# PE-side waits before the token gather of the expert pipeline

A Trainium2 kernel in raw Bass, reviewed for correctness before it was run.

## The reference

~~~python
import math
import jax, jax.numpy as jnp
from jax import lax
import numpy as np
D_MODEL = 1024
BATCH = 1
SEQ = 512
DEPTH = 1
SSD_HEADDIM = 64
SSD_HEADS = 24
SSD_INNER = SSD_HEADS * SSD_HEADDIM
SSD_GROUPS = 4
SSD_STATE = 128
SSD_CONV = 5
SSD_CHUNK = 128
SSD_BC = 2 * SSD_GROUPS * SSD_STATE
XBC_DIM = SSD_INNER + SSD_BC
S5_GROUP = 16
S5_WIDTH = 768
S5_GROUPS = S5_WIDTH // S5_GROUP
S5_STATE = 64
N_BRANCHES = 2
IN_COLS = SSD_INNER + XBC_DIM + 2 * SSD_HEADS + S5_WIDTH + N_BRANCHES * D_MODEL
SPLITS = (SSD_INNER, SSD_INNER + XBC_DIM, SSD_INNER + XBC_DIM + 2 * SSD_HEADS,
          SSD_INNER + XBC_DIM + 2 * SSD_HEADS + S5_WIDTH)
N_EXPERTS = 16
EXPERT_FF = 2816
CAPACITY_FACTOR = 2
DEEPNORM_ALPHA = (2.0 * DEPTH) ** 0.25
DEEPNORM_BETA = (8.0 * DEPTH) ** -0.25
LN_EPS = 1e-5
RMS_EPS = 1e-5
F32 = jnp.float32
kernel_name = "hybrid_ssd_s5_ec_moe_deepnorm"
def _layer_norm(x, g, b):
    xf = x.astype(F32)
    mu = jnp.mean(xf, -1, keepdims=True)
    var = jnp.mean(jnp.square(xf - mu), -1, keepdims=True)
    return ((xf - mu) * lax.rsqrt(var + LN_EPS) * g.astype(F32) + b.astype(F32)).astype(x.dtype)
def _dwconv_centred(x, w, b):
    k = w.shape[0]
    y = lax.conv_general_dilated(x, w[:, None, :].astype(x.dtype), window_strides=(1,),
                                 padding=[(k // 2, k // 2)],
                                 dimension_numbers=('NWC', 'WIO', 'NWC'),
                                 feature_group_count=x.shape[-1])
    return y + b.astype(x.dtype)
def _ssd_scan(xh, dt, a, bm, cm):
    bsz, l, h, p = xh.shape
    g, n = bm.shape[-2:]
    hg = h // g
    q = SSD_CHUNK
    c = l // q
    xdt = (xh.astype(F32) * dt[..., None]).reshape(bsz, c, q, g, hg, p)
    bc = bm.astype(F32).reshape(bsz, c, q, g, n)
    cc = cm.astype(F32).reshape(bsz, c, q, g, n)
    cs = jnp.cumsum((dt * a).reshape(bsz, c, q, g, hg), axis=2)
    seg = cs[:, :, :, None] - cs[:, :, None, :]
    mask = jnp.tril(jnp.ones((q, q), bool))[None, None, :, :, None, None]
    decay = jnp.where(mask, jnp.exp(jnp.where(mask, seg, 0.0)), 0.0)
    cb = jnp.einsum('bcqgn,bcsgn->bcqsg', cc, bc)
    wts = cb[..., None] * decay
    y_diag = jnp.einsum('bcqsgh,bcsghp->bcqghp', wts, xdt)
    last = cs[:, :, -1:]
    xw = xdt * jnp.exp(last - cs)[..., None]
    states = jnp.einsum('bcsgn,bcsghp->bcghpn', bc, xw)
    chunk_decay = jnp.exp(last[:, :, 0])
    def step(carry, inp):
        st, dec = inp
        return carry * dec[..., None, None] + st, carry
    init = jnp.zeros((bsz, g, hg, p, n), F32)
    _, prev = lax.scan(step, init, (jnp.moveaxis(states, 1, 0), jnp.moveaxis(chunk_decay, 1, 0)))
    prev = jnp.moveaxis(prev, 0, 1)
    y_off = jnp.einsum('bcqgn,bcghpn->bcqghp', cc, prev) * jnp.exp(cs)[..., None]
    return (y_diag + y_off).reshape(bsz, l, h, p)
def _ssd_branch(z, xbc, dt_raw, conv_w, conv_b, a_log_f, a_log_b, dt_bias_f, dt_bias_b,
                d_skip, norm_g, w_out):
    bsz, l, _ = z.shape
    xbc = jax.nn.silu(_dwconv_centred(xbc, conv_w, conv_b))
    xs, bm, cm = jnp.split(xbc, [SSD_INNER, SSD_INNER + SSD_BC // 2], axis=-1)
    xh = xs.reshape(bsz, l, SSD_HEADS, SSD_HEADDIM)
    bm = bm.reshape(bsz, l, SSD_GROUPS, SSD_STATE)
    cm = cm.reshape(bsz, l, SSD_GROUPS, SSD_STATE)
    dt_f_raw, dt_b_raw = jnp.split(dt_raw.astype(F32), 2, axis=-1)
    dt_f = jax.nn.softplus(dt_f_raw + dt_bias_f.astype(F32))
    dt_b = jax.nn.softplus(dt_b_raw + dt_bias_b.astype(F32))
    a_f = -jnp.exp(a_log_f.astype(F32))
    a_b = -jnp.exp(a_log_b.astype(F32))
    flip = lambda t: jnp.flip(t, axis=1)
    y_f = _ssd_scan(xh, dt_f, a_f, bm, cm)
    y_b = flip(_ssd_scan(flip(xh), flip(dt_b), a_b, flip(bm), flip(cm)))
    y = y_f + y_b + xh.astype(F32) * d_skip.astype(F32)[:, None]
    y = y.reshape(bsz, l, SSD_INNER) * jax.nn.silu(z.astype(F32))
    y = y.reshape(bsz, l, SSD_GROUPS, SSD_INNER // SSD_GROUPS)
    y = y * lax.rsqrt(jnp.mean(y * y, -1, keepdims=True) + RMS_EPS)
    y = y.reshape(bsz, l, SSD_INNER) * norm_g.astype(F32)
    return y.astype(z.dtype) @ w_out
def _s5_direction(ug, a_re, a_im, log_step, b_re, b_im):
    lam = lax.complex(a_re.astype(F32), a_im.astype(F32))
    step = jnp.exp(log_step.astype(F32))[:, None]
    a_bar = jnp.exp(lam * step)
    b_bar = ((a_bar - 1.0) / lam)[..., None] * lax.complex(b_re.astype(F32), b_im.astype(F32))
    bu = jnp.einsum('blgk,gpk->blgp', ug.astype(F32).astype(jnp.complex64), b_bar)
    a_seq = jnp.broadcast_to(a_bar, (1, ug.shape[1]) + a_bar.shape)
    def combine(e1, e2):
        a1, b1 = e1
        a2, b2 = e2
        return a2 * a1, a2 * b1 + b2
    _, states = lax.associative_scan(combine, (a_seq, bu), axis=1)
    return states
def _s5_branch(u, a_re_f, a_im_f, log_step_f, a_re_b, a_im_b, log_step_b,
               b_re, b_im, c_re, c_im, d_skip, w_glu_a, w_glu_b):
    bsz, l, _ = u.shape
    ug = u.reshape(bsz, l, S5_GROUPS, S5_GROUP)
    s_f = _s5_direction(ug, a_re_f, a_im_f, log_step_f, b_re, b_im)
    s_b = jnp.flip(_s5_direction(jnp.flip(ug, 1), a_re_b, a_im_b, log_step_b, b_re, b_im), 1)
    c = lax.complex(c_re.astype(F32), c_im.astype(F32))
    y = jnp.real(jnp.einsum('blgp,gkp->blgk', s_f + s_b, c)).reshape(bsz, l, S5_WIDTH)
    y = y + u.astype(F32) * d_skip.astype(F32)
    y = jax.nn.gelu(y).astype(u.dtype)
    return (y @ w_glu_a) * jax.nn.sigmoid(y @ w_glu_b)
def _expert_choice_ffn(x, w_router, w_e1, w_e3, w_e2):
    bsz, n, d = x.shape
    cap = CAPACITY_FACTOR * n // N_EXPERTS
    aff = jax.nn.softmax((x @ w_router).astype(F32), axis=-1)
    gate, idx = lax.top_k(jnp.swapaxes(aff, 1, 2), cap)
    xin = jax.vmap(lambda xb, ib: xb[ib])(x, idx)
    hid = jax.nn.silu(jnp.einsum('becd,edf->becf', xin, w_e1)) * jnp.einsum('becd,edf->becf', xin, w_e3)
    y = jnp.einsum('becf,efd->becd', hid, w_e2) * gate[..., None].astype(x.dtype)
    flat_idx = (idx + (jnp.arange(bsz, dtype=idx.dtype) * n)[:, None, None]).reshape(-1)
    out = jax.ops.segment_sum(y.reshape(-1, d), flat_idx, num_segments=bsz * n)
    return out.reshape(bsz, n, d)
def _layer(h, w_in, conv_w, conv_b, ssd_a_log_f, ssd_a_log_b, ssd_dt_bias_f, ssd_dt_bias_b,
           ssd_d, ssd_norm_g, w_out_ssd, s5_a_re_f, s5_a_im_f, s5_log_step_f, s5_a_re_b,
           s5_a_im_b, s5_log_step_b, s5_b_re, s5_b_im, s5_c_re, s5_c_im, s5_d, w_glu_a, w_glu_b,
           w_o, ln1_g, ln1_b, w_router, w_e1, w_e3, w_e2, ln2_g, ln2_b):
    proj = h @ w_in
    z, xbc, dt_raw, u, gates = jnp.split(proj, SPLITS, axis=-1)
    y_a = _ssd_branch(z, xbc, dt_raw, conv_w, conv_b, ssd_a_log_f, ssd_a_log_b,
                      ssd_dt_bias_f, ssd_dt_bias_b, ssd_d, ssd_norm_g, w_out_ssd)
    y_b = _s5_branch(u, s5_a_re_f, s5_a_im_f, s5_log_step_f, s5_a_re_b, s5_a_im_b, s5_log_step_b,
                     s5_b_re, s5_b_im, s5_c_re, s5_c_im, s5_d, w_glu_a, w_glu_b)
    g_a, g_b = jnp.split(gates, 2, axis=-1)
    mix = jax.nn.sigmoid(g_a) * y_a + jax.nn.sigmoid(g_b) * y_b
    h = _layer_norm(DEEPNORM_ALPHA * h + mix @ w_o, ln1_g, ln1_b)
    h = _layer_norm(DEEPNORM_ALPHA * h + _expert_choice_ffn(h, w_router, w_e1, w_e3, w_e2), ln2_g, ln2_b)
    return h
def setup_inputs(seed: int = 0) -> dict:
    key = jax.random.key(seed)
    ks = iter(jax.random.split(key, 48))
    L_ = DEPTH
    def nrm(shape, scale):
        return jax.random.normal(next(ks), (L_,) + shape, F32) * scale
    def unif(shape, lo, hi):
        return jax.random.uniform(next(ks), (L_,) + shape, F32, lo, hi)
    def dt_bias():
        dt = jnp.exp(unif((SSD_HEADS,), math.log(1e-3), math.log(1e-1)))
        return dt + jnp.log(-jnp.expm1(-dt))
    a_im_base = jnp.pi * jnp.arange(S5_STATE, dtype=F32)
    inp = {}
    inp["x"] = jax.random.normal(next(ks), (BATCH, SEQ, D_MODEL), F32)
    inp["w_in"] = nrm((D_MODEL, IN_COLS), D_MODEL ** -0.5)
    inp["conv_w"] = nrm((SSD_CONV, XBC_DIM), SSD_CONV ** -0.5)
    inp["conv_b"] = nrm((XBC_DIM,), 0.01)
    inp["ssd_a_log_f"] = jnp.log(unif((SSD_HEADS,), 1.0, 16.0))
    inp["ssd_a_log_b"] = jnp.log(unif((SSD_HEADS,), 1.0, 16.0))
    inp["ssd_dt_bias_f"] = dt_bias()
    inp["ssd_dt_bias_b"] = dt_bias()
    inp["ssd_d"] = 1.0 + nrm((SSD_HEADS,), 0.1)
    inp["ssd_norm_g"] = 1.0 + nrm((SSD_INNER,), 0.02)
    inp["w_out_ssd"] = nrm((SSD_INNER, D_MODEL), SSD_INNER ** -0.5)
    inp["s5_a_re_f"] = -0.5 + nrm((S5_GROUPS, S5_STATE), 0.01)
    inp["s5_a_im_f"] = a_im_base + nrm((S5_GROUPS, S5_STATE), 0.01)
    inp["s5_log_step_f"] = unif((S5_GROUPS,), math.log(1e-3), math.log(1e-1))
    inp["s5_a_re_b"] = -0.5 + nrm((S5_GROUPS, S5_STATE), 0.01)
    inp["s5_a_im_b"] = a_im_base + nrm((S5_GROUPS, S5_STATE), 0.01)
    inp["s5_log_step_b"] = unif((S5_GROUPS,), math.log(1e-3), math.log(1e-1))
    inp["s5_b_re"] = nrm((S5_GROUPS, S5_STATE, S5_GROUP), (2 * S5_GROUP) ** -0.5)
    inp["s5_b_im"] = nrm((S5_GROUPS, S5_STATE, S5_GROUP), (2 * S5_GROUP) ** -0.5)
    inp["s5_c_re"] = nrm((S5_GROUPS, S5_GROUP, S5_STATE), S5_STATE ** -0.5)
    inp["s5_c_im"] = nrm((S5_GROUPS, S5_GROUP, S5_STATE), S5_STATE ** -0.5)
    inp["s5_d"] = nrm((S5_WIDTH,), 1.0)
    inp["w_glu_a"] = nrm((S5_WIDTH, D_MODEL), S5_WIDTH ** -0.5)
    inp["w_glu_b"] = nrm((S5_WIDTH, D_MODEL), S5_WIDTH ** -0.5)
    inp["w_o"] = nrm((D_MODEL, D_MODEL), DEEPNORM_BETA * D_MODEL ** -0.5)
    inp["ln1_g"] = 1.0 + nrm((D_MODEL,), 0.02)
    inp["ln1_b"] = nrm((D_MODEL,), 0.02)
    inp["w_router"] = nrm((D_MODEL, N_EXPERTS), D_MODEL ** -0.5)
    inp["w_e1"] = nrm((N_EXPERTS, D_MODEL, EXPERT_FF), D_MODEL ** -0.5)
    inp["w_e3"] = nrm((N_EXPERTS, D_MODEL, EXPERT_FF), D_MODEL ** -0.5)
    inp["w_e2"] = nrm((N_EXPERTS, EXPERT_FF, D_MODEL), DEEPNORM_BETA * EXPERT_FF ** -0.5)
    inp["ln2_g"] = 1.0 + nrm((D_MODEL,), 0.02)
    inp["ln2_b"] = nrm((D_MODEL,), 0.02)
    return inp
def reference(x, w_in, conv_w, conv_b, ssd_a_log_f, ssd_a_log_b, ssd_dt_bias_f, ssd_dt_bias_b,
              ssd_d, ssd_norm_g, w_out_ssd, s5_a_re_f, s5_a_im_f, s5_log_step_f, s5_a_re_b,
              s5_a_im_b, s5_log_step_b, s5_b_re, s5_b_im, s5_c_re, s5_c_im, s5_d, w_glu_a, w_glu_b,
              w_o, ln1_g, ln1_b, w_router, w_e1, w_e3, w_e2, ln2_g, ln2_b):
    h = x
    for i in range(DEPTH):
        h = _layer(h, w_in[i], conv_w[i], conv_b[i], ssd_a_log_f[i], ssd_a_log_b[i],
                   ssd_dt_bias_f[i], ssd_dt_bias_b[i], ssd_d[i], ssd_norm_g[i], w_out_ssd[i],
                   s5_a_re_f[i], s5_a_im_f[i], s5_log_step_f[i], s5_a_re_b[i], s5_a_im_b[i],
                   s5_log_step_b[i], s5_b_re[i], s5_b_im[i], s5_c_re[i], s5_c_im[i], s5_d[i],
                   w_glu_a[i], w_glu_b[i], w_o[i], ln1_g[i], ln1_b[i], w_router[i], w_e1[i],
                   w_e3[i], w_e2[i], ln2_g[i], ln2_b[i])
    return h
_drawn_inputs = setup_inputs
def setup_inputs(seed=0):
    import zlib
    import numpy as np
    out = dict(_drawn_inputs(seed))
    spreads = {}
    factors = {'conv_b': 8.0,
     'ssd_d': 3.826,
     'ssd_norm_g': 21.216,
     's5_a_re_f': 64.0,
     's5_a_im_f': 49.064,
     's5_log_step_f': 46.264,
     's5_a_re_b': 64.0,
     's5_a_im_b': 47.632,
     's5_log_step_b': 46.096,
     's5_b_re': 46.56,
     's5_b_im': 46.424,
     's5_c_re': 47.352,
     's5_c_im': 46.072,
     'ln1_b': 2.742,
     'ln2_g': 24.356,
     'ln2_b': 23.056,
     'w_glu_b': 18.232,
     's5_d': 2.925,
     'w_glu_a': 2.694}
    for name, (base, spread) in spreads.items():
        noise = np.random.default_rng([zlib.crc32(name.encode()), seed]).standard_normal(out[name].shape)
        drawn = base * np.exp(spread * noise) if base else spread * noise
        out[name] = __import__('jax').numpy.asarray(drawn.astype(out[name].dtype))
    for name, factor in factors.items():
        out[name] = (out[name] * factor).astype(out[name].dtype)
    return out
~~~

## The kernel before

This version deadlocked:

~~~text
DeadlockException: Deadlock detected!
simulate(): machine quiescent with 9 timeline(s) still parked — deadlock:
  core 0 I-10885: parked on SemWait { wait: SyncWait { sync_type: semaphore, id: 213, ant_name: Some("silu_half"), wait_mode: sem_ge_imm, wait_value: Some(7), wait_reg: None }, receive_overhead_ns: 11 }
  core 0 I-11219: parked on SemWait { wait: SyncWait { sync_type: semaphore, id: 96, ant_name: Some("barrier_Pool_Activation_PE_DVE_SP_gather"), wait_mode: sem_ge_imm, wait_value: Some(4), wait_reg: None }, receive_overhead_ns: 8 }
  core 0 I-3050: parked on SemWait { wait: SyncWait { sync_type: semaphore, id: 208, ant_name: Some("xin_ps"), wait_mode: sem_ge_imm, wait_value: Some(3), wait_reg: None }, receive_overhead_ns: 8 }
  core 0 I-3052: parked on DeviceAcquire { device: Engine { engine: Activation, component: WAIT_STAGE }, role: OTHER, parts: DeviceParts { mask: 65535, mode: 0 } }
  core 0 I-3054: parked on DeviceAcquire { device: Engine { engine: Activation, component: WAIT_STAGE }, role: OTHER, parts: DeviceParts { mask: 65535, mode: 0 } }
  core 0 I-3056: parked on DeviceAcquire { device: Engine { engine: Activation, component: WAIT_STAGE }, role: OTHER, parts: DeviceParts { mask: 65535, mode: 0 } }
  core 0 I-3058: parked on DeviceAcquire { device: Engine { engine: Activation, component: WAIT_STAGE }, role: OTHER, parts: DeviceParts { mask: 65535, mode: 0 } }
[cut]
~~~

Parts that the change does not touch are left out, as marked.

~~~python
from contextlib import ExitStack
import numpy as np
import concourse.bass as bass
from concourse import mybir
F32 = mybir.dt.float32
ALU = mybir.AluOpType
ACT = mybir.ActivationFunctionType
AX = mybir.AxisListType
P = 128
D_MODEL, SEQ = 1024, 512
KT = D_MODEL // P
TT = SEQ // P
HEADS, HEADDIM, GROUPS = 24, 64, 4
HG = HEADS // GROUPS
GI = HG * HEADDIM
INNER = HEADS * HEADDIM
XBC = INNER + 2 * GROUPS * P
CONV = 5
S5_W, S5_K, S5_P = 768, 16, 64
S5_G = S5_W // S5_K
GP = S5_G // 2
T = 4
NC = SEQ // T
PARAMS = 22
QB = 4
NQ = GP // QB
COL_Z, COL_XBC = 0, INNER
COL_DT = COL_XBC + XBC
COL_U = COL_DT + 2 * HEADS
COL_GA = COL_U + S5_W
COL_GB = COL_GA + D_MODEL
EXPERTS, FF = 16, 2816
CAP = 2 * SEQ // EXPERTS
CHUNKS = ((0, 1024), (1024, 1024), (2048, 768))
PAIRS = EXPERTS // 2
SLOTS, SLOT = 16, 2048
U_SLICES = (0, 1, 4, 6)
ALPHA = 2.0 ** 0.25
EPS = 1e-5
TWO_PI = 2 * np.pi
# ... lines 41 to 43 left out
ROUND = 12582912.0
PI_LIM = 3.1415925
# ... lines 46 to 96 left out
def encoder(nc, A, out):
    SL = weight_slices()
    GROUPS_E = expert_groups()
# ... lines 100 to 103 left out
    FIRST_GATE = 4
    FIRST_XBC = FIRST_GATE + 4
    FIRST_Z = FIRST_XBC + XBC // 512
    GATES = 4 * TT
    EARLY = 2
    gates_before = [EARLY] + [min(GATES, EARLY + 4 + 2 * q) for q in range(NQ)]
    FIRST_MIX = FIRST_Z + GROUPS
    NW = 2
    w_dram = {"w_in": A["w_in"][0], "w_out": A["w_out_ssd"][0], "glu_a": A["w_glu_a"][0],
              "glu_b": A["w_glu_b"][0], "w_o": A["w_o"][0]}
    u_dram = nc.dram_tensor("u_scratch", (S5_W, T, NC), F32, kind="Internal").ap()
    y_dram = nc.dram_tensor("y_scratch", (S5_W, T, NC), F32, kind="Internal").ap()
    g_dram = nc.dram_tensor("gate_scratch", (4, P, TT, 512), F32, kind="Internal").ap()
    toep_dram = nc.dram_tensor("toeplitz_scratch", (S5_W, (2 * T - 1) * S5_K), F32, kind="Internal").ap()
    with ExitStack() as ctx:
        WORDS = 53200
        arena = ctx.enter_context(nc.sbuf_tensor("arena", [P, WORDS], F32))
        ps = ctx.enter_context(nc.psum_tensor("ps", [P, 8, 512], F32))
        def sem(name):
            return ctx.enter_context(nc.semaphore(name))
        C = Space(arena, 0, 2300)
# ... lines 125 to 136 left out
        R = Space(arena, C0, W0)
# ... lines 138 to 141 left out
        S = Space(arena, R.at, W0)
        x_nat = S.take(TT, D_MODEL)
        vbd = x_nat.rearrange("p a b -> p (a b)").rearrange("p (n g d r c) -> p n g d r c", n=2, g=QB, d=2, r=2)
        U = S.take(GP, NC)
        M = S.take(GP, P)
# ... lines 147 to 158 left out
        LEVELS = 7
# ... lines 160 to 163 left out
        E = Space(arena, S.at, W0)
# ... lines 165 to 169 left out
        X = S.take(2, 2, 2, QB, NC)
# ... lines 171 to 173 left out
        Z_AHEAD = 2
        S = Space(arena, yT_at, W0)
# ... lines 176 to 191 left out
        S = Space(arena, S.at, W0)
        dmat, uf, emat, gmat = S.take(HG, P), S.take(HG, P), S.take(HG, P), S.take(2, HG, P)
        S = Space(arena, S2.at - 4 * SEQ, W0)
        rhs_f, rhs_b = S.take(HG, P), S.take(HG, P)
        S = Space(arena, mix_at, W0)
# ... lines 197 to 199 left out
        RING = 12 * 2048
        S = Space(arena, max(S.at, C0 + RING), W0)
# ... lines 202 to 215 left out
        S = Space(arena, C0 + RING, mix_end)
# ... lines 217 to 236 left out
        rexp_done aff_ready affT_ps affT_copied slotT_ready slot_ps slots_ready sel_ready xin_ps xin_copied
        selT_ps selT_copied up_ps silu_half hid_ready hidT_ps hidT_copied y_ps ye_copied sc_ps acc_added acc_init group_used ln2_var
        ln2_std ln2_ready out_stored""".split()
        sems = {n: sem(n) for n in names}
# ... lines 241 to 433 left out
        def _(act):
# ... lines 435 to 510 left out
            H = HEADS
# ... lines 512 to 650 left out
            def hidden_columns(p, ch):
                i, tiles = 3 * p + ch, CHUNKS[ch][1] // P
                for j in range(2):
                    act.wait_ge(s.hidT_ps, 2 * i + j + 1)
                    nt = min(4, tiles - 4 * j)
                    f(hidT[:, 4 * j:4 * j + nt, :].rearrange("p a b -> p (a b)"), ps[:, 6 + j, 0:P * nt], ACT.Copy).then_inc(s.hidT_copied, 1)
            def expert_rows(p):
                for j in range(2):
# ... lines 659 to 680 left out
        def _(pe):
# ... lines 682 to 742 left out
            H = HEADS
# ... lines 744 to 788 left out
                        r = mm(o, vbd[:, q % 2, g, k // 2, k % 2, :], X[:, q % 2, k // 2, k % 2, g, :], False, k == 3)
                r.then_inc(s.y5_ps, 1)
            pe.wait_ge(s.seg_exp, 1)
            pe.wait_ge(s.gate_copied, EARLY)
            for q in range(NQ):
                toeplitz(q)
                states(q)
                if q >= 1:
                    outputs(q - 1)
                for t in range(gates_before[q], gates_before[q + 1]):
                    if t >= gates_before[q] + 2:
                        pe.wait_ge(s.gate_copied, t - 1)
                    elif t % 2 == 0:
                        pe.wait_ge(s.toep_built, q + 1)
                    elif q >= 1:
                        pe.wait_ge(s.y5_copied, q)
                    gate(t, (4, 7)[t % 2])
            pe.wait_ge(s.F_read, 2 * NQ)
            for b in range(XBC // 512 + 1):
                if b < XBC // 512:
                    w = slice_wait()
                    for j in range(4):
                        i = 4 * b + j
                        if i == 2:
                            outputs(NQ - 1)
                        if i >= 2:
                            pe.wait_ge(s.xbc_raw, i - 1)
                        for k in range(KT):
                            r = mm(ps[:, i % 2, :], w[:, k, P * j:P * j + P], xT[:, k, :], k == 0, k == KT - 1)
                        r.then_inc(s.xbc_ps, 1)
                for j in range(4):
                    i = 4 * (b - 1) + j
                    if 0 <= i < 16:
                        pe.wait_ge(s.silu_done, i + 1)
                        if i >= 2:
                            pe.wait_ge(s.nat_copied, i - 1)
                        src = xc[:, j, :] if i < 12 else bT[:, i - 12, :]
                        for c in range(TT):
                            r = pe.transpose(ps[:, 2 + i % 2, P * c:P * c + P], src[:, P * c:P * c + P], ident)
                        r.then_inc(s.nat_ps, 1)
            def z_tile(g, c, w):
                t = g * TT + c
                if t >= 2:
                    pe.wait_ge(s.z_silu, t)
                for k in range(KT):
                    r = mm(ps[:, int(t == 1), 0:GI], xT[:, k, P * c:P * c + P], w[:, k, 0:GI], k == 0, k == KT - 1)
                r.then_inc(s.z_ps, 1)
            def added_states(g, j):
                for d, c in ((0, j), (1, TT - 1 - j)):
                    i = 6 * g + 2 * j + d
                    pe.wait_ge(s.xw_ready, i + 1)
                    if i >= 2:
                        pe.wait_ge(s.carried, i - 1)
                    mm(ps[:, 6 + d, 0:GI], bn[:, c, P * g:P * g + P], xw[:, d, :], True, True).then_inc(s.st_ps, 1)
            def scores_and_segments(i):
                g, c = divmod(i, TT)
                q = slice(P * c, P * c + P)
                if i >= 1:
                    pe.wait_ge(s.g_ready, i)
                mm(ps[:, 4, 0:P], bT[:, g, q], cT[:, g, q], True, True).then_inc(s.cb_ps, 1)
                pe.wait_ge(s.mats_ready, 2 * i + 1)
                if i >= 1:
                    pe.wait_ge(s.segm_exp, i)
                for a in range(2):
                    o = ps[:, 2 + a, 0:GI].rearrange("p (h q) -> p h q", h=3)
                    mm(o, m_gt, rhs_f[:, 3 * a:3 * a + 3, :], True, False)
                    r = mm(o, m_lt, rhs_b[:, 3 * a:3 * a + 3, :], False, True)
                r.then_inc(s.segm_ps, 1)
            def y_products(i):
                g, c = divmod(i, TT)
                q = slice(P * c, P * c + P)
                ahead = 2 * min(c, TT - 1) if g + 1 < GROUPS else 0
                pe.wait_ge(s.carried, 6 * (g + 1) + ahead)
                if i >= 1:
                    pe.wait_ge(s.y_read, i)
                if c >= 1:
                    mm(ps[:, 6, 0:GI], cT[:, g, q], st[:, g % 2, 0, c - 1, :], True, True)
                if c < TT - 1:
                    mm(ps[:, 7, 0:GI], cT[:, g, q], st[:, g % 2, 1, c, :], True, True)
                pe.wait_ge(s.g_ready, i + 1)
                for j in range(HG):
                    h0 = GI * g + HEADDIM * j
                    r = mm(ps[:, 5, HEADDIM * j:HEADDIM * j + HEADDIM], gmat[:, i % 2, j, :], xs[:, c, h0:h0 + HEADDIM], True, True)
                r.then_inc(s.yd_ps, 1)
            def y_transposed(i):
                pe.wait_ge(s.yn_ready, i + 1)
                if i >= 1:
                    pe.wait_ge(s.yt_copied, 3 * i)
                for j in range(3):
                    r = pe.transpose(ps[:, 1, P * j:P * (j + 1)], ty[:, 4, P * j:P * j + P], ident)
                r.then_inc(s.yt_ps, 1)
            w = slice_wait()
            pe.wait_ge(s.xbc_raw, 20)
            z_tile(0, 0, w)
            pe.wait_ge(s.silu_done, 17)
            pe.wait_ge(s.nat_copied, 16)
            scores_and_segments(0)
            pe.wait_ge(s.silu_done, 20)
            for j in range(TT - 1):
                added_states(0, j)
                if j + 1 < Z_AHEAD:
                    z_tile(0, j + 1, w)
            pe.wait_ge(s.z_silu, 2)
            for i in range(GROUPS * TT):
                g, c = divmod(i, TT)
                if i + 1 < GROUPS * TT:
                    scores_and_segments(i + 1)
                y_products(i)
                if i >= 1:
                    y_transposed(i - 1)
                if i + Z_AHEAD < GROUPS * TT:
                    if (i + Z_AHEAD) % TT == 0:
                        w = slice_wait()
                    z_tile(*divmod(i + Z_AHEAD, TT), w)
                if g + 1 < GROUPS and c < TT - 1:
                    pe.wait_ge(s.y_read, i + 1)
                    added_states(g + 1, c)
            nk = 6
            for m in range(6):
                lhs, halves = (yT, 2) if m % 3 == 2 else (ysT, 1)
                if m == 0:
                    pe.wait_ge(s.ysT_ready, S5_W // P)
                    pe.wait_ge(s.z_silu, GROUPS * TT)
                    pe.wait_ge(s.segm_exp, GROUPS * TT)
                    pe.wait_ge(s.g_ready, GROUPS * TT)
                if m == 1:
                    y_transposed(GROUPS * TT - 1)
                    pe.wait_ge(s.yt_copied, 3 * GROUPS * TT)
                    pe.wait_ge(s.y_read, GROUPS * TT)
                for half in range(halves):
                    w = slice_wait()
                    for c in range(TT):
                        if half == 0 and m >= 2:
                            pe.wait_ge(*before(m - 2, c))
                        for kk in range(nk):
                            r = mm(ps[:, m_bank[m % 2][c], :], lhs[:, nk * half + kk, P * c:P * c + P], w[:, kk, :],
                                   half == 0 and kk == 0, half == halves - 1 and kk == nk - 1)
                        if half == halves - 1:
                            r.then_inc(s.mix_ps, 1)
                        elif c == TT - 1:
                            r.then_inc(s.slice_used, 1)
            w_o = []
            def mix_transposed(c):
                pe.wait_ge(s.mix_ready, TT + c + 1)
                if c == 0:
                    pe.wait_ge(*before(4, TT - 1))
                else:
                    pe.wait_ge(s.mixT_copied, 2 * c)
                for j in range(2):
                    for k in range(4):
                        kk = 4 * j + k
                        r = pe.transpose(ps[:, 2 * j, P * k:P * k + P], mix[:, c, P * kk:P * kk + P], ident)
                    r.then_inc(s.mixT_ps, 1)
            def out_product(c):
                pe.wait_ge(s.mixT_copied, 2 * (c + 1))
                if c == 1:
                    pe.wait_ge(s.mix_read, 4 * TT)
                if c >= 2:
                    pe.wait_ge(s.wo_read, 2 * (c - 1))
                for j in range(2):
                    if c == 0:
                        w_o.append(slice_wait())
                    for k in range(KT):
                        r = mm(ps[:, o_bank[c % 2][j], :], mixT[:, c % 2, k, :], w_o[j][:, k, :], k == 0, k == KT - 1)
                    r.then_inc(s.wo_ps, 1)
            def router(c):
                pe.wait_ge(s.h_ready, c + 1)
                for j in range(2):
                    if 2 * c + j >= 1:
                        pe.wait_ge(s.hT_copied, 2 * c + j)
                    for k in range(4):
                        kk = 4 * j + k
                        r = pe.transpose(ps[:, 1, P * k:P * k + P], h[:, c, P * kk:P * kk + P], ident)
                    r.then_inc(s.hT_ps, 1)
                pe.wait_ge(s.hT_copied, 2 * (c + 1))
                pe.wait_ge(s.wr_loaded, 16)
                for k in range(KT):
                    r = mm(ps[:, 5, EXPERTS * c:EXPERTS * c + EXPERTS], hT[:, k, :], w_r[:, k, :], k == 0, k == KT - 1)
                r.then_inc(s.logit_ps, 1)
            for c in range(TT + 3):
                if 3 <= c:
                    router(c - 3)
                if c < TT:
                    mix_transposed(c)
                if 1 <= c <= TT:
                    out_product(c - 1)
            pe.wait_ge(s.aff_ready, 1)
            for c in range(TT):
                r = pe.transpose(ps[0:EXPERTS, 3, P * c:P * c + P], aff[:, c, :], ident)
            r.then_inc(s.affT_ps, 1)
            pe.wait_ge(s.slotT_ready, 1)
            for c in range(TT):
                r = pe.transpose(ps[:, 4, EXPERTS * c:EXPERTS * c + EXPERTS], cum[:, P * c:P * c + P], ident[0:EXPERTS, 0:EXPERTS])
            r.then_inc(s.slot_ps, 1)
            def weights(g, which, e, w):
                u = first_unit[g] + 2 * which + e
                pe.wait_ge(slot_loaded[u % SLOTS], 16 * (u // SLOTS + 1))
                return slots[u % SLOTS][:, 0:2 * w].rearrange("p (k f) -> p k f", k=2)
            def gather(p):
                pe.wait_ge(s.sel_built, p + 1)
                pe.wait_ge(s.hidT_copied, 6 * p)
                if p >= 1:
                    pe.wait_ge(s.selT_copied, p)
                for j in range(2):
                    for k in range(4):
                        for c in range(TT):
                            kk = 4 * j + k
                            r = mm(ps[:, 6 + j, P * k:P * k + P], h[:, c, P * kk:P * kk + P],
                                   sel[:, c].rearrange("p a b -> p (a b)"), c == 0, c == TT - 1)
                    r.then_inc(s.xin_ps, 1)
            def up(p, ch):
                i, w = 3 * p + ch, CHUNKS[ch][1]
                hw = w // 2
                if ch == 0:
                    pe.wait_ge(s.xin_copied, 2 * p + 2)
                pe.wait_ge(s.hid_ready, 2 * i)
                for k2 in range(KT // 2):
                    g = ("up", p, ch, k2)
                    for which in range(2):
                        wt = [weights(g, which, e, w) for e in range(2)]
                        for kk in range(2):
                            k = 2 * k2 + kk
                            for n_ in range(2):
                                for e in range(2):
                                    r = mm(ps[64 * e:64 * e + 64, 2 * which + n_, 0:hw], xin[:, k, 64 * e:64 * e + 64],
                                           wt[e][:, kk, hw * n_:hw * n_ + hw], k == 0, k == KT - 1)
                                if k == KT - 1:
                                    r.then_inc(s.up_ps, 1)
                    if k2 < KT // 2 - 1:
                        r.then_inc(s.group_used, 1)
            def turn(p, ch):
                i, tiles = 3 * p + ch, CHUNKS[ch][1] // P
                pe.wait_ge(s.hid_ready, 2 * i + 2)
                if ch < 2:
                    pe.wait_ge(s.hidT_copied, 2 * i)
                    pe.wait_ge(s.acc_added, 2 * TT * (p if ch else max(p - 1, 0)))
                    pe.wait_ge(s.xin_copied, 2 * p + 2)
                elif p + 1 < PAIRS:
                    pe.wait_ge(s.xin_copied, 2 * p + 4)
                else:
                    pe.wait_ge(s.selT_copied, p + 1)
                for j in range(2):
                    for k in range(min(4, tiles - 4 * j)):
                        t = 4 * j + k
                        r = pe.transpose(ps[:, 6 + j, P * k:P * k + P], hid[:, P * t:P * t + P], ident)
                    r.then_inc(s.hidT_ps, 1)
            def down(p, ch):
                i, pairs = 3 * p + ch, CHUNKS[ch][1] // 256
                pe.wait_ge(s.hidT_copied, 2 * i + 2)
                if ch == 0 and p >= 1:
                    pe.wait_ge(s.ye_copied, 2 * p)
                for j in range(pairs):
                    g = ("down", p, ch, j)
                    wt = [weights(g, 0, e, D_MODEL) for e in range(2)]
                    final = ch == 2 and j == pairs - 1
                    for t in range(2):
                        for n_ in range(2):
                            for e in range(2):
                                r = mm(ps[64 * e:64 * e + 64, 4 + n_, :], hidT[:, 2 * j + t, 64 * e:64 * e + 64],
                                       wt[e][:, t, 512 * n_:512 * n_ + 512], ch == 0 and j == 0 and t == 0, final and t == 1)
                            if final and t == 1:
                                r.then_inc(s.y_ps, 1)
                    if not final:
                        r.then_inc(s.group_used, 1)
            def scatter(p):
                for k in range(2 * TT):
                    c, j = divmod(k, 2)
                    if k < 2:
                        pe.wait_ge(s.ye_copied, 2 * p + k + 1)
                        pe.wait_ge(s.hidT_copied, 2 * min(3 * (p + 1) + 1, 3 * PAIRS))
                    else:
                        pe.wait_ge(s.acc_added, 2 * TT * p + k - 1)
                    mm(ps[:, 6 + k % 2, :], selgT[:, c, :], ye[:, 512 * j:512 * j + 512], True, True).then_inc(s.sc_ps, 1)
            def gates_transposed(p):
                pe.wait_ge(s.sel_ready, p + 1)
                pe.wait_ge(s.hidT_copied, 6 * p + 4)
                for k in range(TT):
                    r = pe.transpose(ps[:, 6, P * k:P * k + P], selg[:, k].rearrange("p a b -> p (a b)"), ident)
                r.then_inc(s.selT_ps, 1)
            gather(0)
            for p in range(PAIRS):
                up(p, 0)
                if p:
                    down(p - 1, 2)
                turn(p, 0)
                up(p, 1)
                if p:
                    scatter(p - 1)
                down(p, 0)
                turn(p, 1)
                gates_transposed(p)
                up(p, 2)
                if p + 1 < PAIRS:
                    gather(p + 1)
                down(p, 1)
                turn(p, 2)
            down(PAIRS - 1, 2)
            scatter(PAIRS - 1)
        @block.vector
        def _(dve):
            n = Steps(dve, s.dve_step)
            tt, ts, stt = dve.tensor_tensor, dve.tensor_scalar, dve.scalar_tensor_tensor
            def reduce_phase(out, x, k, tmp, ready=None):
                n.link(ts(k, x, 1.0 / TWO_PI, ROUND, ALU.mult, ALU.add))
                n.link(ts(k, k, -ROUND, None, ALU.add))
                n.link(stt(tmp, k, -PI_1, x, ALU.mult, ALU.add))
                n.link(stt(out, k, -PI_2, tmp, ALU.mult, ALU.add))
                n.link(stt(tmp, k, -PI_3, out, ALU.mult, ALU.add))
                r = ts(out, tmp, PI_LIM, -PI_LIM, ALU.min, ALU.max)
                if ready is None:
                    n.link(r)
                else:
                    r.then_inc(ready, 1)
                    dve.wait_ge(ready, 1)
            def cmul(o_re, o_im, a_re, a_im, b_re, b_im, t):
                tt(t[0], a_re, b_re, ALU.mult)
                tt(t[1], a_im, b_im, ALU.mult)
                tt(t[2], a_re, b_im, ALU.mult)
                n.link(tt(t[3], a_im, b_re, ALU.mult))
                tt(o_re, t[0], t[1], ALU.subtract)
                n.link(tt(o_im, t[2], t[3], ALU.add))
            def maps(q):
                gs = slice(QB * q, QB * q + QB)
                if q >= 1:
                    dve.wait_ge(s.v_ready, q)
                if q >= 2:
                    dve.wait_ge(s.toep_ps, q - 1)
                    dve.wait_ge(s.bd_ready, q - 1)
                tv = [x.rearrange("p g c -> p (g c)")[:, 0:QB * 80].rearrange("p (g i k) -> p g i k", g=QB, k=S5_K) for x in (zr, zi, t1, t2)]
                for d in range(2):
                    powers = pt[:, d, :, d, gs, :]
                    out = vc[:, q % 2]
                    c_re, c_im = (mid2(c_map[:, r, gs, :], T + 1) for r in range(2))
                    p_re, p_im = (last(powers[:, r], S5_K) for r in range(2))
                    for t, (x, y) in enumerate(((p_re, c_re), (p_im, c_im), (p_re, c_im), (p_im, c_re))):
                        n.done(tt(tv[t], x, y, ALU.mult))
                    n.wait()
                    n.done(tt(out[:, :, d, 0, :].rearrange("p g (i k) -> p g i k", k=S5_K), tv[0], tv[1], ALU.subtract))
                    ins = stt(out[:, :, d, 1, :], tv[2].rearrange("p g i k -> p g (i k)"), -1.0,
                               tv[3].rearrange("p g i k -> p g (i k)"), ALU.mult, ALU.subtract)
                    if d == 0:
                        n.link(ins)
                    else:
                        ins.then_inc(s.v_ready, 1)
                        n.wait()
                        dve.wait_ge(s.v_ready, q + 1)
            for i in range(2 * TT):
                c, j = divmod(i, 2)
                dve.wait_ge(s.xT_ps, i + 1)
                dve.tensor_copy(xT[:, 4 * j:4 * j + 4, P * c:P * c + P],
                                ps[:, i % 2, :].rearrange("p (a b) -> p a b", a=4)).then_inc(s.xT_copied, 1)
            dve.wait_ge(s.params_loaded, 16 * PARAMS)
            for d in range(2):
                r = dve.tensor_copy(par_raw[:, 3 * d + 2, :].rearrange("g (b p) -> g b p", b=2), last(ls_raw[:, d, :], S5_P))
            r.then_inc(s.ls_filled, 1)
            dve.wait_ge(s.vec_ps, 1)
            for r in range(2):
                n.done(dve.tensor_copy(c_map[:, r].rearrange("p g k -> p (g k)"), ps[:, 2 + r, 0:GP * S5_K]))
            n.done(dve.tensor_copy(conv_w, ps[:, 4, 144:244].rearrange("p (k t) -> p t k", k=CONV)))
            n.done(dve.tensor_copy(conv_b, ps[:, 4, 244:264]))
            n.done(dve.tensor_copy(norm_g, ps[:, 4, 264:276]))
            n.done(dve.tensor_copy(d_col, ps[0:32, 4, 276:300]))
            n.done(tt(eye2, ident[0:32, 0:16], ident[0:32, 16:32], ALU.add))
            dve.tensor_copy(par.rearrange("p a b c -> p (a b c)"), ps[:, 4, 0:6 * GP]).then_inc(s.par_ready, 1)
            dve.wait_ge(s.par_ready, 1)
            n.wait()
            n.done(tt(d_diag, first(eye2, GP), last(d_col, S5_K), ALU.mult))
            a_re, a_im = par[:, :, 0, :], par[:, :, 1, :]
            v = lambda i: small[:, i]
            dve.wait_ge(s.step_exp, 1)
            tt(v(1), a_re, v(0), ALU.mult).then_inc(s.lr_ready, 1)
            n.link(tt(v(2), a_im, v(0), ALU.mult))
            reduce_phase(v(4), v(2), v(7), v(8), s.theta_ready)
            dve.wait_ge(s.tanh_done, 1)
            n.link(ts(v(10), v(3), -1.0, 1.0, ALU.mult, ALU.add))
            n.link(dve.reciprocal(v(11), v(10)))
            n.link(stt(v(12), v(3), 2.0, v(11), ALU.mult, ALU.mult))
            n.link(ts(v(13), v(12), 1.0, None, ALU.add))
            dve.wait_ge(s.sin_done, 1)
            n.link(stt(v(14), v(6), 2.0, v(6), ALU.mult, ALU.mult))
            n.link(ts(v(15), v(14), -1.0, 1.0, ALU.mult, ALU.add))
            n.link(tt(v(16), v(12), v(15), ALU.mult))
            n.done(tt(v(17), v(16), v(14), ALU.subtract))
            n.done(tt(v(18), v(13), v(5), ALU.mult))
            n.done(tt(v(19), v(13), v(15), ALU.mult))
            tt(v(20), a_re, a_re, ALU.mult)
            n.link(tt(v(21), a_im, a_im, ALU.mult))
            n.link(tt(v(22), v(20), v(21), ALU.add))
            n.done(dve.reciprocal(v(23), v(22)))
            n.done(ts(v(24), a_im, -1.0, None, ALU.mult))
            n.wait()
            cmul(v(25), v(26), v(17), v(18), a_re, v(24), [small[:, 27 + i] for i in range(4)])
            n.done(tt(v(25), v(25), v(23), ALU.mult))
            n.done(tt(v(26), v(26), v(23), ALU.mult))
            n.wait()
            dve.wait_ge(s.b_loaded, 32)
            tb = [vc.rearrange("p a b c d e -> p (a b c d e)")[:, GP * S5_K * i:GP * S5_K * (i + 1)].rearrange("p (g k) -> p g k", g=GP)
                  for i in range(4)]
            for d in range(2):
                q_re, q_im = last(small[:, 25, d], S5_K), last(small[:, 26, d], S5_K)
                cmul(bbar[:, d, 0], bbar[:, d, 1], q_re, q_im, b_raw[:, 0], b_raw[:, 1], tb)
            n.done(dve.memset(X[:, 0, 0, :, :, 0:1], 0.0))
            n.done(dve.memset(X[:, 1, 0, :, :, 0:1], 0.0))
# ... lines 1192 to 1239 left out
            def recur(q, d):
# ... lines 1241 to 1244 left out
                F = [ps[:, 2 * d + r, :].rearrange("p (g c) -> p g c", g=QB) for r in range(2)]
                if d == 1:
                    F = [x[:, :, ::-1] for x in F]
# ... lines 1248 to 1265 left out
                L = NC - 1
# ... lines 1267 to 1479 left out
NAMES = ["x", "w_in", "conv_w", "conv_b", "ssd_a_log_f", "ssd_a_log_b", "ssd_dt_bias_f", "ssd_dt_bias_b", "ssd_d",
# ... lines 1481 to 1483 left out
def kernel(**inputs):
# ... lines 1485 to 1488 left out
    aps = {n: nc.dram_tensor(f"in_{n}", arrays[f"in_{n}"].shape, F32, kind="ExternalInput").ap() for n in NAMES}
    out = nc.dram_tensor("out", (1, SEQ, D_MODEL), F32, kind="ExternalOutput").ap()
# ... lines 1491 to 1493 left out
~~~

## The change

The expert loop gathers the next pair's tokens early, between the third up-projection of one pair and its second down-projection, so that the copies into `xin` overlap with matmuls. The gather writes PSUM banks 6 and 7, which also hold the hidden transposes and the gate transposes. The edit makes the gather of pair p wait for exactly the hidden transposes issued before it, which is `6p - 2` copies. The first gather needs no such wait.

~~~diff
--- before.py
+++ after.py
@@ -985,10 +985,10 @@
                 pe.wait_ge(slot_loaded[u % SLOTS], 16 * (u // SLOTS + 1))
                 return slots[u % SLOTS][:, 0:2 * w].rearrange("p (k f) -> p k f", k=2)
             def gather(p):
                 pe.wait_ge(s.sel_built, p + 1)
-                pe.wait_ge(s.hidT_copied, 6 * p)
                 if p >= 1:
+                    pe.wait_ge(s.hidT_copied, 6 * p - 2)
                     pe.wait_ge(s.selT_copied, p)
                 for j in range(2):
                     for k in range(4):
                         for c in range(TT):
~~~

## The check

The check is the build for the chip, then a run in the instruction-level simulator with its race detector on. The run must end, and the outputs must be finite and agree with the reference within bounds. The ways it can end:

A. it passes
B. a data race: two accesses to the same memory (SBUF, PSUM or DRAM) that nothing orders, a PSUM bank conflict among them
C. a semaphore race: a wait that different increments can meet, or an increment or clear that is not ordered with a wait and can change what the wait sees
D. deadlock or hang: instructions wait on each other for ever, whether the build finds the cycle, the simulator stops, or the run times out
E. NaN or inf turns up in an output or on the way
F. wrong values: finite, but they differ from the reference by more than the check allows
G. a read of memory that was never written or still holds another tile's data, or an access out of bounds
H. the build refuses the kernel: no space, an operand or instruction that the hardware rules do not allow, or a check of the builder such as low-precision accumulation
I. the chip stops the program with an error

## The review, before the run

**The changed wait against its increments.** Every `turn(p, ch)` raises `hidT_ps` twice, because 8 or 6 tiles both fill two groups. `hidden_columns` answers with two `hidT_copied`, so a pair gives 6. In PE order `gather(p + 1)` stands after `turn(p, 1)` and before `turn(p, 2)`. The most that `hidT_copied` can have reached there is 2·(3p+2) = 6p+4.

The old wait in `gather(1)` asked for 6 when only 4 could exist. That fits the trace, where ACT sits on `xin_ps` ≥ 3, the first half of `gather(1)`. The new wait for `gather(1)` is 4, for `gather(2)` 10 and for `gather(7)` 40. Each equals the copies already issued, so the wait can be met. `gates_transposed(p)` already waits for `6 * p + 4`, so the new wait adds no further demand.

**Banks 6 and 7, use by use.**
- `gather(p)` follows `turn(p-1, 1)` on both banks, ordered by `6 * p - 2`. It follows `gates_transposed(p-1)` on bank 6, ordered by `selT_copied, p`.
- `turn(p, 2)` follows the gather, ordered by `xin_copied, 2 * p + 4`. For p = 7 there is no gather. It waits for `selT_copied` 8, and `gates_transposed(7)` already waited for `hidT_copied` 46.
- `turn(p, 0)` follows `turn(p-1, 2)`, ordered by `hidT_copied, 2 * i`.
- `scatter(p)` follows `turn(p+1, 0)`, ordered by `hidT_copied` 6p+8, and by 48 for the last pair. Inside it, `acc_added` at `k - 1` frees the bank used at k−2.
- `turn(p, 1)` follows `scatter(p-1)`, ordered by `acc_added` 8p.
- For `gather(0)` the removed wait was ≥ 0, so nothing changes.

The Trainium skill's PSUM page says two engines on one bank and quadrant at once collide. Each reuse above waits for the reader's completion, and the two halves of a step use different banks.

**SBUF buffers used again.**
- `xin` is rewritten after `xin_ps` from `gather(p+1)`, which follows `up(p, 2)`, the last reader, on PE. The skill's tensor engine page says matmuls complete in program order, so that increment covers the reads.
- `hidT` has one buffer. Each `turn(i)` comes after `down(i-1)` on PE, so the ACT copy cannot overtake a reader.
- `hid` is safe in the same way, since `turn(i)` lies between `up(i)` and `up(i+1)`.
- `ye` and `selgT` are rewritten only after `y_ps` or `selT_ps` steps that follow the previous scatter.

**PSUM accumulation.** Banks 4 and 5 stay open from `down(p, 0)` to `down(p, 2)`. The work in between uses other banks. The two experts write partitions 0–63 and 64–127, which are separate quadrants, so one start flag does not clear the other's bits. A restart waits for `ye_copied, 2 * p`.

**Progress after the gather.** `down(0, 1)` needs `hidT_copied` 4, which is there. `turn(0, 2)` needs `xin_copied` 4, and ACT was parked on exactly those copies. `up(1, 0)` needs `hid_ready` 6. `down(0, 2)` needs `hidT_copied` 6, which `turn(0, 2)` makes possible. `scatter(0)` needs `hidT_copied` 8, which `turn(1, 0)` feeds. `turn(1, 1)` needs `acc_added` 8, which `scatter(0)` feeds. No PE wait asks for a later PE step.

In the trace a `silu_half` waiter stands at 7, which is pair 1 at two halves per chunk, so pair 0's hidden work has finished. `sel_built` 2 must come before that point in its engine's order, or `gather(1)` would still stall.

**Least trust.** The place is the omitted ACT and DVE expert loops from pair 1 on. If the `selT` copy stood after the next `xin` copies on ACT, `selT_copied` would block the same gather. The weight slots around `down(p, 2)` also run past the old stopping point for the first time. The visible waits are written for this order, and slot reuse had already wrapped three times in pair 0 (56 units over 16 slots).

**Numerics and shapes.** Neither is touched.

Chances: A 0.74, B 0.06, C 0.02, D 0.10, E 0.01, F 0.04, G 0.02, H 0.005, I 0.005.

Forecast: A

## The result

The version passed the check. It also gave the right result on a Trainium2 chip.

## Why

**The changed wait.** In PE order, pair 0 runs `gather(0)`, `up(0, 0)`, `turn(0, 0)`, `up(0, 1)`, `down(0, 0)`, `turn(0, 1)`, `gates_transposed(0)`, `up(0, 2)`, `gather(1)`, `down(0, 1)`, `turn(0, 2)`. Each `turn` raises `hidT_ps` twice, and `hidden_columns` answers with two increments of `hidT_copied`. Two turns stand before `gather(1)`, so the semaphore can reach 4 there.

The version before asked for `6 * p`, which is 6. The missing two belong to `turn(0, 2)`, later on the same PE queue, so PE waited for its own later work. The trace agrees. A waiter on `xin_ps` stands at 3, `gather(0)` supplies 2, and the third would come from the first half of `gather(1)`. The printed lines do not include PE's own wait, as the list is cut.

The new value `6 * p - 2` equals the copies owed by turns already issued: 4 for p = 1 and 40 for p = 7. The guard `if p >= 1:` keeps the expression from reaching -2 at p = 0.

**The wait is now implied.** `gates_transposed(p - 1)` stands earlier on PE and waits for `6 * p + 4` with its own p, which is `6p - 2` in the gather's terms. By count the new line therefore blocks nothing further, and a value that was too low would also have done no harm. A value only one higher would bring the deadlock back. Neither variant was run.

**Banks 6 and 7 around the gather.**
- Before it, bank 6 holds the gate transposes. `pe.wait_ge(s.selT_copied, p)` orders their reader before the gather's matmuls. Without that line nothing printed would keep the matmuls off bank 6 while it is still read (not run).
- After it, `turn(p, 2)` reuses both banks. It waits for `pe.wait_ge(s.xin_copied, 2 * p + 4)`, which counts the two copies of pair p + 1. With `2 * p + 2`, as in the branch for `ch < 2`, the wait would already be met and the transposes could overwrite tokens not yet copied (not run).

**Progress beyond the old stop.** `down(0, 1)` needs `hidT_copied` 4, which is present. `turn(0, 2)` needs `xin_copied` 4, which follows from `gather(1)`. `down(0, 2)` needs `hidT_copied` 6, supplied by `turn(0, 2)`. `scatter(0)` needs 8, supplied by `turn(1, 0)`. `turn(1, 1)` needs `acc_added` 8, supplied by `scatter(0)`. Each supplier stands earlier on PE than its waiter.

**Single buffers.** The copies into `xin` are left out, but the trace's `xin_ps` waiter at 3 shows that they wait for `xin_ps` from a gather that follows `up(p, 2)`, the last reader of `xin`. `hidT` is rewritten only after a `turn` that follows the previous `down` on PE. Moving the gather ahead of `up(p, 2)` would take the first protection away (not run).

**What the evidence does not settle.** The activation and vector expert loops are mostly left out, so their side of `selT_copied`, `sel_built` and `acc_added` is shown only by the pass. The version before stopped at `gather(1)`, so the later pairs rest on one simulator pass and the chip result. No run omits the gather's wait altogether, so its redundancy rests on the count alone.

## On a chip

The check passed in the simulator with its race detector on. On the chip a PSUM collision can return wrong data near the edge of the overlap even without an error being raised. This rests on the Trainium skill's PSUM page. Here the version also gave the right result on a Trainium2 chip.

## The review in hindsight

The review was right. The decisive step was the count at the changed line: "The most that `hidT_copied` can have reached there is 2·(3p+2) = 6p+4." It compared this with the old demand of 6 and the new demand of 4 for `gather(1)`, and tied the old one to the `xin_ps` waiter at 3. The walk from `down(0, 1)` to `turn(1, 1)` then found no second wait of the same kind among the PE waits it listed.

One supporting step leans on less than it says. "In the trace a `silu_half` waiter stands at 7, which is pair 1 at two halves per chunk" assumes two increments per chunk, yet the lines that raise `silu_half` are left out. The printed code shows that `up` raises `up_ps` four times per chunk and that PE counts `hid_ready` at two per chunk, which fits the assumption but does not prove it. The step bears on whether `sel_built` reaches 2 in time, which the review left as a condition and the pass met.

## What to carry to other kernels

When a stage moves earlier in an engine's instruction order, recompute every semaphore value it waits for from the producers that now stand before it on that engine. A value that includes a producer further down the same queue is a deadlock, as the version before showed. Then list the neighbouring uses of the same PSUM banks and SBUF buffers in the new order, and check that each reuse waits for the readers of the use just before it. After lifting a deadlock, walk the waits past the old stopping point as well, because the deadlocked run did not reach them.
